# A change to a kernel

A Trainium2 kernel in raw Bass. Each change is traced through the code before it is run; then its result is given, and at the end why.

## The inputs

From the reference program:

~~~python
D_MODEL = 1024
BATCH = 1
SEQ = 512
DEPTH = 2
ATTN_HEAD_DIM = 64
ATTN_HEADS = D_MODEL // 128
ATTN_KV_HEADS = ATTN_HEADS // 4
ROPE_DIM = ATTN_HEAD_DIM // 4
ROPE_THETA = 500000.0
WINDOW = 128
ATTN_BLOCK = 128
MLSTM_HEAD_DIM = 128
MLSTM_HEADS = D_MODEL // 256
MLSTM_CHUNK = 64
CONV_WIDTH = 4
N_EXPERTS = 16
N_GROUPS = 4
EXPERTS_PER_GROUP = N_EXPERTS // N_GROUPS
TOP_K = 2
D_FF_EXPERT = D_MODEL // 2
MOE_BLOCK = 256
EPS = 1e-6
ATTN_Q_W = ATTN_HEADS * ATTN_HEAD_DIM
ATTN_KV_W = ATTN_KV_HEADS * ATTN_HEAD_DIM
MLSTM_W = MLSTM_HEADS * MLSTM_HEAD_DIM
IN_WIDTHS = (ATTN_Q_W, ATTN_KV_W, ATTN_KV_W, 2 * MLSTM_W, MLSTM_W, MLSTM_HEADS, MLSTM_HEADS, MLSTM_W, D_MODEL, D_MODEL)
D_IN = ATTN_Q_W + 2 * ATTN_KV_W + 4 * MLSTM_W + 2 * MLSTM_HEADS + 2 * D_MODEL
kernel_name = "hybrid_swa_mlstm_grouped_moe_trunk"
~~~

The reference program's inputs, by name, type and shape:

~~~text
x: float32 [1, 512, 1024]
c: float32 [1, 1024]
positions: int32 [1, 512]
ada_w: float32 [2, 1024, 6144]
ada_b: float32 [2, 6144]
norm_mix_w: float32 [2, 1024]
norm_ffn_w: float32 [2, 1024]
w_in: float32 [2, 1024, 4872]
b_igate: float32 [2, 4]
b_fgate: float32 [2, 4]
q_norm_w: float32 [2, 64]
k_norm_w: float32 [2, 64]
sinks: float32 [2, 8]
conv_w: float32 [2, 4, 1024]
conv_b: float32 [2, 1024]
mlstm_norm_w: float32 [2, 512]
w_attn_up: float32 [2, 512, 1024]
w_mlstm_up: float32 [2, 512, 1024]
w_out: float32 [2, 1024, 1024]
router_w: float32 [1024, 16]
router_bias: float32 [16]
w_gate: float32 [2, 16, 1024, 512]
w_up: float32 [2, 16, 1024, 512]
w_down: float32 [2, 16, 512, 1024]
~~~

## The kernel

This version passes the check below. Parts that the changes do not touch are left out, as marked.

~~~python
from contextlib import ExitStack
import numpy as np
import concourse.bass as bass
from concourse import mybir
ALU = mybir.AluOpType
ACT = mybir.ActivationFunctionType
F32 = mybir.dt.float32
BF16 = mybir.dt.bfloat16
I32 = mybir.dt.int32
U32 = mybir.dt.uint32
AX = mybir.AxisListType
P = 128
# ... lines 13 to 15 left out
MB = 64
# ... lines 17 to 50 left out
def trunk(nc, x, c, positions, ada_w, ada_b, norm_mix_w, norm_ffn_w, w_in, b_igate, b_fgate,
          q_norm_w, k_norm_w, sinks, conv_w, conv_b, mlstm_norm_w, w_attn_up, w_mlstm_up, w_out,
          router_w, router_bias, w_gate, w_up, w_down, out):
    _, S, D = x.shape
    DEPTH = ada_w.shape[0]
    NT = S // P
# ... lines 57 to 70 left out
    MAXB = (2 * S + E * (MB - 1)) // MB
    ROWS = (MAXB * MB + P - 1) // P * P
# ... lines 73 to 79 left out
    with ExitStack() as ctx:
# ... lines 81 to 121 left out
        xg = [mflat[0:MB, 0:D], mflat[MB:2 * MB, 0:D]]
        xT = mflat[:, 1024:1024 + KD * MB].rearrange("p (k r) -> p k r", k=KD)
        hsil = mflat[:, 1536:2048]
        hx = mflat[0:MB, 2048:2560]
        hxT = mflat[:, 2560:2560 + FC * MB].rearrange("p (k r) -> p k r", k=FC)
        yb = mflat[:, 3072:3584]
        kept = [mflat[:, 3584:4096], yb]
        picks = regU[:, 256:1024].rearrange("p (i n) -> p i n", i=NT)
        pick_part = [regP[:, 512 * k:512 * k + 512].rearrange("p (i a r) -> p i a r", i=NT, a=2) for k in range(2)]
        pickT = [regP[:, 512 * a:512 * a + 512] for a in range(2)]
# ... lines 132 to 146 left out
        idx = regU[0:MB, P:P + 32].bitcast(I32)
        idx_at = regU[0:MB, P + 32:P + 34].bitcast(I32)
# ... lines 149 to 155 left out
        ident = sb("ident", [P, P])
# ... lines 157 to 204 left out
        ps = [ctx.enter_context(nc.psum_tensor(f"bank{b}", [P, 512], F32)) for b in range(8)]
        kept_bank = [ps[0:2], ps[6:8], ps[2:4], ps[0:2]]
        pj = ps[0:2]
# ... lines 208 to 244 left out
        dve_step, pow_ask, pow_done = (lsem(n) for n in ("dve_step", "pow_ask", "pow_done"))
# ... lines 246 to 265 left out
        picks_step, picks_built, picks_turned, picks_taken, kept_ready, kept_read = (esem(n) for n in (
            "picks_step", "picks_built", "picks_turned", "picks_taken", "kept_ready", "kept_read"))
# ... lines 268 to 300 left out
        def ready(eng, name, i=0):
            g = GI[(name, i)]
            eng.wait_ge(pj_ready, g + 1)
            return pj[g % 2], pj_free[g % 2]
# ... lines 305 to 486 left out
        def _(pool):
# ... lines 488 to 500 left out
            po.memset(ident[:, :], 0.0)
# ... lines 502 to 504 left out
            po.affine_select(out=ident[:, :], in_=ident[:, :], compare_op=ALU.not_equal, fill=1.0, base=0,
# ... lines 506 to 514 left out
            for k in range(8):
                po.memset(thr[:, k:k + 1], float(MB * k) if k else -1.0)
# ... lines 517 to 577 left out
        def _(act):
# ... lines 579 to 584 left out
            def normalise(t, i):
                wait_head(act, head_pow, t, NT, i + 1)
                ac.activation(xn[:, i, :], xs[:, i, :], ACT.Copy, scale=rs[:, i:i + 1]).then_inc(head_xn, 1)
# ... lines 588 to 593 left out
            def head_rows(t):
                for j in range(HEAD_ADA):
# ... lines 596 to 598 left out
                    ac.activation(mrow[:, j % 2, :], pj[j % 2][:, :], ACT.Copy).then_inc(head_row, 1)
# ... lines 600 to 615 left out
            with act.Fori(0, DEPTH) as l:
                for i in range(NT):
                    bank, free = ready(act, "q", i)
                    ac.activation(qk_rows[:, i, 0:512], bank[:, :], ACT.Copy)
# ... lines 620 to 623 left out
                    ac.activation(qk_rows[:, i, 512:640], bank[:, 0:128], ACT.Copy)
                    ac.activation(v_rows[i], bank[:, 128:256], ACT.Copy)
# ... lines 626 to 630 left out
                ac.activation(gate_parts, bank[:, :], ACT.Copy).then_inc(gates_f, 1)
# ... lines 632 to 640 left out
                def conv_act(m):
# ... lines 642 to 644 left out
                    ac.activation(conv_u[:, m % 2, 3:515], bank[:, :], ACT.Copy).then_inc(conv_in, 1)
# ... lines 646 to 654 left out
                def qkT_evac(i):
                    bank, free = ready(act, "qT", i)
                    ac.activation(qkT[:, 0:4, P * i:P * i + P], bank[:, :].rearrange("p (c t) -> p c t", c=4), ACT.Copy).then_inc(free, 1)
                    bank, free = ready(act, "kT", i)
                    ac.activation(qkT[:, 4:6, P * i:P * i + P], bank[:, 0:256].rearrange("p (c t) -> p c t", c=2), ACT.Copy).then_inc(free, 1)
# ... lines 660 to 668 left out
                def att_pt(u):
# ... lines 670 to 673 left out
                    ac.activation(pT[:, u % 2, 1, :], att_t[1][:, :], ACT.Copy).then_inc(pt_evac, 1)
                def att_o(u):
                    n = u // HKV
                    act.wait_ge(o_ready, u // 2 + 1)
                    for g in range(HKV):
                        o4 = ps[6][64 * g:64 * g + 64, :].rearrange("p (a b t) -> p b a t", a=2, b=2)
                        for odd in range(2):
                            last = ac.activation(attn_o[64 * odd:64 * odd + 64, 2 * g:2 * g + 2, P * n:P * n + P], o4[:, odd], ACT.Copy)
                    last.then_inc(o_evac, 1)
                for s in range(16):
# ... lines 684 to 687 left out
                    elif s < 12:
# ... lines 689 to 692 left out
                        ac.activation(vaug[:, i, :, 0:DM], bank[:, :].rearrange("p (h n) -> p h n", h=HM), ACT.Copy).then_inc(free, 1)
# ... lines 694 to 713 left out
                for q in range(4):
                    ins = ac.activation(colR[:, :, q, :], bank[:, :].rearrange("p (i n) -> p i n", i=NT)[:, :, 32 * q:32 * q + HM], ACT.Copy)
                ins.then_inc(free, 1)
                act.wait_ge(free, GI[("rT", 0)] // 2 + 1)
                def m_act_a(u):
                    c_, h = u // HM, u % HM
                    act.wait_ge(ma_ready, u + 1)
                    if u >= 2:
                        act.wait_ge(mb_ready, u - 1)
                    b = 2 + u % 2
                    ac.activation(ke[:, u % 2, :], ps[b][:, 0:P], ACT.Copy, scale=colR[:, c_, 2, h:h + 1])
                    ac.activation(ex[:, u % 2, :], argm[:, h, P * c_:P * c_ + P], ACT.Exp, bias=colR[:, c_, 0, h:h + 1]).then_inc(ma_act, 1)
                def m_act_b(u):
                    c_, h = u // HM, u % HM
                    act.wait_ge(mb_ready, u + 1)
                    if c_ > 0:
                        if u >= HM + 2:
                            act.wait_ge(c_upd, u - 1)
                        ac.activation(icb[:, u % 2, :], ps[4 + u % 2][:, 256:256 + DM + 1], ACT.Copy,
                                      scale=colR[:, c_, 1, h:h + 1]).then_inc(ic_ready, 1)
                act.wait_ge(pj_free[GI[("mubc", HM - 1)] % 2], GI[("mubc", HM - 1)] // 2 + 1)
                act.wait_ge(pj_free[GI[("mubc", HM - 2)] % 2], GI[("mubc", HM - 2)] // 2 + 1)
                for j in range(8):
                    bank, free = ready(act, "ga", j)
                    ac.activation(merged[:, j, :], bank[:, :], ACT.Tanh, scale=0.5).then_inc(free, 1)
                    for u in (2 * j, 2 * j + 1):
                        m_act_a(u)
                        if u >= 1:
                            m_act_b(u - 1)
                m_act_b(15)
                for j in range(8):
                    bank, free = ready(act, "gb", j)
                    if j >= 2:
                        act.wait_ge(merged_ready, j - 1)
                    ac.activation(tb[:, j % 2, :], bank[:, :], ACT.Tanh, scale=0.5).then_inc(free, 1)
                for i in range(NT):
                    act.wait_ge(x_upd, 2 * i + 2)
                    if i:
                        act.wait_ge(ffn_sq, i)
                    ac.activation(squares, xs[:, i, :], ACT.Square, accum_out=ss[:, 4 + i:5 + i]).then_inc(ffn_sq, 1)
                    act.wait_ge(xt_there, 2 * i + 1)
                    ac.activation(xtile[:, 0:4, :].rearrange("p k t -> p (k t)"), ps[4][:, :], ACT.Copy).then_inc(xt_low, 1)
                    act.wait_ge(rl_there, i + 1)
                    ac.activation(rl_rows, ps[6][:, 0:P], ACT.Copy).then_inc(rl_taken, 1)
                    act.wait_ge(xn_ready, i + 1)
                    act.dma_start(xlin[P * i:P * i + P, :], xn[:, i, :]).then_inc(rows_out, 16)
                act.wait_ge(z_there, 1)
                ac.activation(rt[:, 0:64], logit, ACT.Exp, scale=-1.0).then_inc(z_there, 1)
                act.wait_ge(first_rows, 1)
                ac.activation(xg[0][:, 0:512], ps[3][0:MB, :], ACT.Copy).then_inc(first_low, 1)
                def xt_act():
                    for k in range(0, KD, 2):
                        last = ac.activation(xT[:, k, :], ps[2][:, MB * k:MB * k + MB], ACT.Identity,
                                             scale=A2[:, k:k + 1], bias=modc[:, 24 + k:25 + k])
                    last.then_inc(xt_evac_a, 1)
                def silu_():
                    ac.activation(hsil[64:P, :], ps[3][0:64, :], ACT.Silu).then_inc(sil_ready, 1)
                def h_evac():
                    ac.activation(hxT[:, :, :].rearrange("p k r -> p (k r)"), ps[4][:, 0:FC * MB], ACT.Copy).then_inc(ht_evac, 1)
                def store_rows(b):
                    wait_reg(act, y_taken, b + 2)
                    for h in range(2):
                        act.dma_start(yd[bass.ds(b * MB, MB), 512 * h:512 * h + 512], yb[64 * h:64 * h + 64, :]).then_inc(y_out, 16)
                wait_reg(act, moe_cleared, l + 1)
                act.wait_ge(xt_ready, 1)
                xt_act()
                act.wait_ge(tables, 1)
                nb = ac.value_load(tabs[0:1, 47:48], min_val=E, max_val=MAXB)
                start_experts(act, l)
                nb2 = ac.value_load(tabs[0:1, 49:50], min_val=E - 2, max_val=MAXB - 2)
                act.wait_ge(gu_ready, 1)
                silu_()
                act.wait_ge(xt_ready, 2)
                xt_act()
                act.wait_ge(ht_ready, 1)
                h_evac()
                with act.Fori(0, nb2) as b:
                    act.wait_ge(gu_ready, b + 2)
                    silu_()
                    act.wait_ge(xt_ready, b + 3)
                    xt_act()
                    act.wait_ge(ht_ready, b + 2)
                    h_evac()
                    store_rows(b)
                act.wait_ge(gu_ready, nb)
                silu_()
                act.wait_ge(xt_ready, nb + 1)
# ... lines 801 to 806 stand in the diff
                        act.wait_ge(combined, i + 1)
                        square(l + 1, i)
                        wait_head(act, head_sq, l + 1, NT, i + 1)
                    normalise(l + 1, 0)
                    normalise(l + 1, 1)
                    wait_reg(act, mod_ready, l + 2)
                    h1_evac(0)
                    h1_evac(1)
                    for i in range(2, NT):
                        act.wait_ge(combined, i + 1)
                        square(l + 1, i)
                        wait_head(act, head_sq, l + 1, NT, i + 1)
                        normalise(l + 1, i)
                act.sem_inc(moe_done, 1)
        @block.tensor
        def _(pe):
            te = nc.tensor
            pe.wait_ge(c_in, 16)
            pe.wait_ge(pool_const, 2)
            te.transpose(ps[2][:, 0:KD], crow, ident[0:KD, 0:KD]).then_inc(c_cols, 1)
            pe.wait_ge(act_const, 1)
            pe.wait_ge(dve_const, 2)
            def paired_sums(bank, rows):
                for q in range(4):
                    ins = te.matmul(bank[:, q:q + 1], paired(rows, q), ones[:, 0:1], start=True, stop=True)
                return ins
            def column_sums(bank, rows):
                for q in range(4):
                    ins = te.matmul(bank[:, q:q + 1], rows[:, P * q:P * q + P], ones[:, 0:1], start=True, stop=True)
                return ins
            def param_columns(t):
                wait_head(pe, params_in, t, 7 * 16, 7 * 16)
                for r in range(2):
                    te.transpose(ps[7][:, P + 16 * r:P + 16 * r + 12], prm2.rearrange("t (p r) -> t r p", r=2)[:, r, :], ident[0:12, 0:12])
                te.transpose(ps[7][:, 0:68], prm, ident[0:68, 0:68]).then_inc(param_cols, 1)
            def head_mods():
                for j in range(HEAD_ADA + 1):
                    if j < HEAD_ADA:
                        pe.wait_ge(head_in[j], 16)
                        if j >= 2:
                            pe.wait_ge(head_row, j - 1)
                        w = head_w[j]
                        for k in range(KD):
                            g = k % 4
                            ins = te.matmul(pj[j % 2][32 * g:32 * g + 32, :], cz[:, k, :], w[:, k, :], start=(k < 4), stop=(k >= 4))
                        ins.then_inc(head_sum, 1)
                    if j >= 1:
                        pe.wait_ge(head_row, j)
                        if j >= 3:
                            pe.wait_ge(head_read, j - 1)
                        column_sums(ps[2 + (j - 1) % 2], mrow[:, (j - 1) % 2, :]).then_inc(head_bc, 1)
            param_columns(0)
            pe.wait_ge(head_read, 1)
            head_mods()
            pe.sem_inc(moe_done, 1)
            with pe.Fori(0, DEPTH) as l:
                start_layer(pe, l)
                def take(name, i=0):
                    g = GI[(name, i)]
                    if g >= 2:
                        pe.wait_ge(pj_free[g % 2], g // 2)
                    return pj[g % 2]
                def mod_sum(n):
                    summed(pe, n)
                    if n >= 2:
                        pe.wait_ge(ada_read, n - 1)
                    if STREAM[n][1] in (4, 5, 10, 11):
                        ins = te.matmul(ada_bank(n), ones[:, :], sum_buf(n), start=True, stop=True)
                    elif STREAM[n][0]:
                        ins = column_sums(ada_bank(n), sum_buf(n))
                    else:
                        ins = paired_sums(ada_bank(n), sum_buf(n))
                    ins.then_inc(ada_total, 1)
                def h1_transposes(i):
                    wait_reg(pe, head_xn, l * NT + i + 1)
                    if i >= 2:
                        pe.wait_ge(h1_low, i - 1)
                        pe.wait_ge(h1_high, i - 1)
                    for k in range(KD):
                        ins = te.transpose(h1_bank(i, k // 4)[:, P * (k % 4):P * (k % 4) + P], xn[:, i, P * k:P * k + P], ident[:, :])
# ... lines 887 to 921 left out
                def qk_transposes(i):
                    pe.wait_ge(qk_ready, i + 1)
                    for name, c0, n in (("qT", 0, 4), ("kT", 4, 2)):
                        bank = take(name, i)
                        for m in range(n):
                            ins = te.transpose(bank[:, P * m:P * m + P], qk_rows[:, i, P * (c0 + m):P * (c0 + m) + P], ident[:, :])
# ... lines 928 to 948 left out
                def att_ptrans(u):
# ... lines 950 to 953 left out
                    for kb in range(0 if n else 1, 2):
                        for h in range(4):
                            ins = te.transpose(att_t[kb][:, P * h:P * h + P], prob[:, u % 2, h, P * kb:P * kb + P], ident[:, :])
# ... lines 957 to 987 left out
                for i in range(NT):
                    ins = te.transpose(bank[:, P * i:P * i + P], rstack[:, P * i:P * i + P], ident[:, :])
                ins.then_inc(pj_ready, 1)
                for h in range(HM):
                    bank = take("mubc", h)
                    te.matmul(bank[:, :], ident[0:HM, h:h + 1].to_broadcast([HM, P]), rows4[:, 5, :], start=True, stop=True).then_inc(pj_ready, 1)
                bank = take("dec")
                for h in range(HM):
                    ins = te.matmul(bank[:, 4 * h:4 * h + 4], ident[0:HM, h:h + 1].to_broadcast([HM, P]), g16[:, 24:28], start=True, stop=True)
# ... lines 997 to 1001 left out
                def m_a(u):
# ... lines 1003 to 1008 left out
                    te.transpose(ps[b][:, 0:P], kf, ident[:, :])
# ... lines 1010 to 1035 left out
                for i in range(NT):
                    pe.wait_ge(hm_ready, i + 1)
                    bank = take("hmT", i)
                    for h in range(HM):
                        ins = te.transpose(bank[:, P * h:P * h + P], mo_t[:, i, P * h:P * h + P], ident[:, :])
                    ins.then_inc(pj_ready, 1)
                for j in range(8):
                    if j >= 2:
                        feature_group("gb", j, hT, 8, 512)
                    if j == 0:
                        for g in (GI[("hmT", NT - 1)], GI[("hmT", NT - 2)]):
                            pe.wait_ge(pj_free[g % 2], g // 2 + 1)
                    feature_group("yb", j, hmT, 4, D)
                    mod_sum(N_HALVED + j)
                pe.wait_ge(merged_ready, 8)
                def x_tile(i):
                    if i:
                        pe.wait_ge(xt_low, i)
                        pe.wait_ge(xt_high, i)
                    for k in range(KD):
                        if k % 4 == 0:
                            pe.wait_ge(x_upd, 2 * i + k // 4 + 1)
                        ins = te.transpose(ps[4 + k // 4][:, P * (k % 4):P * (k % 4) + P], paired(xs[:, i, :], k), ident[:, :])
                        if k % 4 == 3:
                            ins.then_inc(xt_there, 1)
                def logits(i):
                    pe.wait_ge(xt_low, i + 1)
                    pe.wait_ge(xt_high, i + 1)
                    if i:
                        pe.wait_ge(rl_taken, i)
                    for k in range(KD):
                        g = k % 4
                        ins = te.matmul(ps[6][32 * g:32 * g + 32, 0:P], rwa[:, k, :], xtile[:, k, :], start=(k < 4), stop=(k >= 4))
                    ins.then_inc(rl_there, 1)
                def by_token(i):
                    pe.wait_ge(rl_taken, i + 1)
                    pe.wait_ge(lg_taken, i + 1)
                    te.matmul(ps[7][:, E * i:E * i + E], rl_rows, fold[:, :], start=True, stop=True).then_inc(lg_there, 1)
                for i in range(NT):
                    for h in range(2):
                        if h == 0 and i == 0:
                            arrived(pe, "wo0")
                            arrived(pe, "wo1")
                        if i == 1 and h == 0:
                            mod_sum(len(STREAM) - 1)
                            pe.wait_ge(rw_folded, 1)
                            for k in range(KD):
                                ins = te.matmul(ps[7][:, E * NT:E * NT + E], modc[:, 24 + k:25 + k].to_broadcast([P, P]), rwz[:, k, 0:E],
                                                start=(k == 0), stop=(k == KD - 1))
                            ins.then_inc(lb_there, 1)
                        if i and h == 1:
                            x_tile(i - 1)
                        bank = take("wo", 2 * i + h)
                        for k in range(KD):
                            ins = te.matmul(bank[:, :], merged[:, k, P * i:P * i + P],
                                            slot(f"wo{k // 4}", 4, D)[:, k % 4, 512 * h:512 * h + 512], start=(k == 0), stop=(k == KD - 1))
                        ins.then_inc(pj_ready, 1)
                    if i:
                        logits(i - 1)
                        by_token(i - 1)
                x_tile(NT - 1)
                logits(NT - 1)
                by_token(NT - 1)
                def keep_busy(n, bank):
                    for _ in range(n):
                        te.matmul(bank[:, 0:256], ident[:, :], mask[:, :], start=True, stop=True)
                keep_busy(11, ps[3])
                pe.wait_ge(routed, 1)
                bank = take("rank")
                for i in range(NT):
                    for j in range(i):
                        te.matmul(bank[:, E * i:E * i + E], onesb[:, :], Mb[:, j, :], start=(j == 0), stop=False)
                    te.matmul(bank[:, E * i:E * i + E], triu[:, :], Mb[:, i, :], start=(i == 0), stop=True)
                for j in range(NT):
                    ins = te.matmul(bank[:, E * NT:E * NT + E], onesb[:, :], Mb[:, j, :], start=(j == 0), stop=(j == NT - 1))
                ins.then_inc(pj_ready, 1)
                keep_busy(2, ps[3])
                pe.wait_ge(first_picked, 1)
                for i in range(NT):
                    for h in range(2):
# ... lines 1116 to 1121 stand in the diff
                                           ident[MB * p:MB * p + MB, MB * p:MB * p + MB])
                    ins.then_inc(xt_ready, 1)
                def gate_up(p):
                    for k in range(KD):
                        for part in range(2):
                            w = (gate_w, up_w)[part][p]
                            ins = te.matmul(ps[3][64 * part:64 * part + 64, :], xT[:, k, :], w[:, k, :], start=(k == 0), stop=(k == KD - 1))
                    ins.then_inc(gu_ready, 1)
                def h_transposes(b):
                    wait_reg(pe, hx_ready, b + 1)
                    for k in range(FC):
                        ins = te.transpose(ps[4][:, MB * k:MB * k + MB], hx[:, P * k:P * k + P], ident[0:MB, 0:MB])
                    ins.then_inc(ht_ready, 1)
                def down(p):
                    for k in range(FC):
                        for half in range(2):
                            ins = te.matmul(ps[5][64 * half:64 * half + 64, :], hxT[:, k, :], down_w[p][k][:, 512 * half:512 * half + 512],
                                            start=(k == 0), stop=(k == FC - 1))
                    ins.then_inc(y_ready, 1)
                def in_buffer(e, products, sems, each, held):
                    def there(p):
                        wait_reg(pe, sems[p], l * (held[p] * each[p]) + (e // BUF) * each[p] + each[p])
                        products(p)
                    with pe.If(e % BUF == 0):
                        there(0)
                    with pe.Else():
                        with pe.If(e % BUF == 1):
                            there(1)
                        with pe.Else():
                            there(2)
                wait_reg(pe, moe_cleared, l + 1)
                pe.wait_ge(first_low, 1)
                pe.wait_ge(first_high, 1)
                x_transposes(0)
                pe.wait_ge(inverse, 1)
# ... lines 1157 to 1162 stand in the diff
                gate_up(0)
                pe.wait_ge(tables, 1)
                nb = te.value_load(tabs[0:1, 47:48], min_val=E, max_val=MAXB)
                start_experts(pe, l)
                nb1 = te.value_load(tabs[0:1, 48:49], min_val=E - 1, max_val=MAXB - 1)
# ... lines 1168 to 1179 stand in the diff
                    pe.wait_ge(xt_evac_a, b + 2)
                    pe.wait_ge(xt_evac_d, b + 2)
                    in_buffer(e1, gate_up, w_gu, (32, 32, 32), (0, 0, 0))
                    with pe.If(b % 2 == 0):
                        wait_reg(pe, xg_in[0], rows_before[0] + (b // 2) * 16 + 16)
                        x_transposes(0)
                    with pe.Else():
                        wait_reg(pe, xg_in[1], rows_before[1] + (b // 2) * 16 + 32)
                        x_transposes(1)
                    pe.wait_ge(ht_evac, b + 1)
# ... lines 1190 to 1195 stand in the diff
                pe.wait_ge(y_taken, nb)
                last = (E - 1) % BUF
                wait_reg(pe, w_dn[last], (l + 1) * (HELD[last] * DN[last]))
                down(last)
                def kept_rows(i, a):
                    for h in range(2):
                        ins = te.matmul(kept_bank[i][h][:, :], pickT[(a + h) % 2][64 * h:64 * h + 64, P * i:P * i + P], kept[a][64 * h:64 * h + 64, :],
                                        start=(a == 0), stop=(a == 1))
                    if a == 1:
                        ins.then_inc(kept_ready, 1)
                pe.wait_ge(picks_taken, 1)
                kept_rows(0, 0)
                pe.wait_ge(y_taken, nb + 1)
                for i in range(NT):
                    if i:
                        if i == 3:
                            pe.wait_ge(kept_read, 1)
                        kept_rows(i, 0)
                    kept_rows(i, 1)
                pe.sem_inc(moe_done, 1)
        @block.vector
        def _(dve):
            ve = nc.vector
            cstep = [0]
            def clink(ins):
                cstep[0] += 1
                ins.then_inc(dve_step, 1)
                dve.wait_ge(dve_step, cstep[0])
            dve.wait_ge(pool_const, 2)
            clink(ve.tensor_tensor(fold[:, :], ident[:, 0:E], ident[:, 32:32 + E], ALU.add))
            clink(ve.tensor_tensor(fold[:, :], fold[:, :], ident[:, 64:64 + E], ALU.add))
            clink(ve.tensor_tensor(fold[:, :], fold[:, :], ident[:, 96:96 + E], ALU.add))
            clink(ve.memset(fold36[:, :], 0.0))
            ve.tensor_copy(fold36[:, 0:4], fold[:, 0:4])
            clink(ve.tensor_copy(fold36[:, 32:36], fold[:, 4:8]))
            ve.memset(g16[:, 0:1], 0.0)
            ve.memset(rows_seen, 0.0)
            ve.sem_inc(dve_const, 2)
            dve.wait_ge(act_const, 1)
            ve.sem_clear(dve_step)
            hn = [0]
            def hlink(ins):
                hn[0] += 1
                ins.then_inc(head_step, 1)
                dve.wait_ge(head_step, hn[0])
            def head_cols(t):
                wait_head(dve, param_cols, t, 1, 1)
                ve.tensor_copy(pc[:, 72:96].rearrange("p (m r) -> p m r", r=2),
                               ps[7][:, P:P + 32].rearrange("p (r m) -> p m r", r=2)[:, 0:12, :])
                hlink(ve.tensor_copy(pc[:, 0:68], ps[7][:, 0:68]))
            def head_mod(raw):
                hlink(ve.tensor_tensor(modc[:, 0:16], raw, pc[:, 52:68], ALU.add))
                hlink(ve.scalar_tensor_tensor(A1[:, :], modc[:, 8:16], 1.0, pc[:, 0:8], ALU.add, ALU.mult))
                ve.sem_inc(mod_ready, 1)
            head_cols(0)
            ve.sem_inc(head_read, 1)
            for j in range(HEAD_ADA):
                dve.wait_ge(head_bc, j + 1)
                hlink(ve.tensor_copy(modc[:, 4 * j:4 * j + 4], ps[2 + j % 2][:, 0:4]))
                ve.sem_inc(head_read, 1)
            head_mod(modc[:, 0:16])
            dve.sem_inc(moe_done, 1)
            def h1_evac(i):
                dve.wait_ge(h1_ready, 2 * i + 2)
                for k in range(4, KD):
                    ins = ve.tensor_scalar(hT[:, k, P * i:P * i + P], h1_bank(i, 1)[:, P * (k - 4):P * (k - 4) + P], A1[:, k:k + 1], modc[:, k:k + 1],
                                           ALU.mult, ALU.add)
                ins.then_inc(h1_high, 1)
            start_layer(dve, 0)
            h1_evac(0)
            h1_evac(1)
            dve.wait_ge(pos_in, 16)
            hlink(ve.tensor_copy(rt[:, 4:8], rt[:, 0:4].bitcast(I32)))
            inv = np.power(np.float32(THETA), -(np.arange(0, ROPE, 2, dtype=np.float32) / np.float32(ROPE)), dtype=np.float32)
            for f in range(HALF):
                ins = ve.tensor_scalar(rt[:, 64:96].rearrange("p (i f) -> p i f", f=HALF)[:, :, f], rt[:, 4:8], float(inv[f]), None, ALU.mult)
            hlink(ins)
            parts, rest = [], 2.0 * np.pi
            for bits in (8, 8, 8):
                e = np.floor(np.log2(rest)) - (bits - 1)
# ... lines 1276 to 1291 left out
            with dve.Fori(0, DEPTH) as l:
# ... lines 1293 to 1640 left out
                link(ve.scalar_tensor_tensor(by_token(cnt), base.unsqueeze(1).to_broadcast([P, NT, E]), float(MB), by_token(bank[:, 0:64]),
# ... lines 1642 to 1647 left out
                block, row = r(780, 2 * NT), r(788, 2 * NT)
                link(ve.tensor_scalar(block, r(772, 2 * NT), 1.0 / MB, 0.5 / MB - 0.5 - 1.0 / MB, ALU.mult, ALU.add))
                link(ve.tensor_scalar(block, block, BIG, None, ALU.add))
                link(ve.tensor_scalar(block, block, -BIG, None, ALU.add))
                link(ve.scalar_tensor_tensor(row, block, -float(MB), r(772, 2 * NT), ALU.mult, ALU.add))
                ve.scalar_tensor_tensor(in_block, io64[:, :].unsqueeze(1).to_broadcast([P, 2 * NT, 64]), 1.0,
                                        row.unsqueeze(2).to_broadcast([P, 2 * NT, 64]), ALU.add, ALU.is_equal)
                dve.wait_ge(first_rows, 1)
                ve.tensor_copy(xg[0][:, 512:D], ps[3][MB:P, :]).then_inc(first_high, 1)
                at_block, at_tile = of_block[:, :, 0:32], of_block[:, :, 32:64]
                link(ve.tensor_tensor(at_block, io64[:, 0:32].unsqueeze(1).to_broadcast([P, 2 * NT, 32]),
                                      block.unsqueeze(2).to_broadcast([P, 2 * NT, 32]), ALU.is_equal))
                link(ve.tensor_tensor(at_tile.rearrange("p (k i) b -> p k i b", k=2), at_block.rearrange("p (k i) b -> p k i b", k=2),
                                      io64[:, 0:NT].unsqueeze(1).unsqueeze(3).to_broadcast([P, 2, NT, 32]), ALU.mult))
                link(ve.tensor_scalar(at_block, at_block, pcol[:, 0:1], None, ALU.mult))
                ve.sem_inc(inverse, 1)
                def xt_dve():
                    for k in range(1, KD, 2):
                        last = ve.tensor_scalar(xT[:, k, :], ps[6][:, MB * k:MB * k + MB], A2[:, k:k + 1], modc[:, 24 + k:25 + k], ALU.mult, ALU.add)
                    last.then_inc(xt_evac_d, 1)
                wait_reg(dve, moe_cleared, l + 1)
                dve.wait_ge(xt_ready, 1)
                xt_dve()
                dve.wait_ge(idx_sum, 1)
                link(ve.tensor_copy(r(800, 32)[0:MB], ps[7][0:MB, P:P + 32]))
                link(ve.scalar_tensor_tensor(idx[:, :], ps[7][0:MB, P + 32:P + 64], float(P), r(800, 32)[0:MB], ALU.mult, ALU.add))
                ve.sem_inc(idx_there, 1)
                tb32, first = regP[0:1, 1152:1664], regP[0:1, 1664:1696]
                link(ve.tensor_tensor(tb32.rearrange("p (b e) -> p b e", e=E), cum[0:1, :].unsqueeze(1).to_broadcast([1, 32, E]),
                                      io64[0:1, 0:32].unsqueeze(2).to_broadcast([1, 32, E]), ALU.is_le))
                link(ve.tensor_reduce(first, tb32.rearrange("p (b e) -> p b e", e=E), AX.X, ALU.add))
                ve.tensor_copy(tabs[0:1, 0:32], first)
                ve.tensor_copy(tabs[0:1, 32:48], cum[0:1, :])
                ve.tensor_scalar(tabs[0:1, 49:50], cum[0:1, E - 1:E], 2.0, None, ALU.subtract)
                link(ve.tensor_scalar(tabs[0:1, 48:49], cum[0:1, E - 1:E], 1.0, None, ALU.subtract))
                link(ve.tensor_tensor(rows_seen[:, 0:2], rows_seen[:, 0:2], rows_seen[:, 2:4], ALU.add))
                link(ve.tensor_copy(tabs[0:1, 50:52], rows_seen[:, 0:2]))
                ve.sem_inc(tables, 1)
                half = rows_seen[:, 2:3]
                link(ve.tensor_scalar(half, cum[0:1, E - 1:E], 0.5, -0.25, ALU.mult, ALU.add))
                link(ve.tensor_scalar(half, half, BIG, None, ALU.add))
                link(ve.tensor_scalar(half, half, -BIG, None, ALU.add))
                link(ve.tensor_scalar(half, half, 16.0, None, ALU.mult))
                link(ve.tensor_scalar(rows_seen[:, 3:4], cum[0:1, E - 1:E], 16.0, None, ALU.mult))
                link(ve.tensor_tensor(rows_seen[:, 3:4], rows_seen[:, 3:4], half, ALU.subtract))
                for k, at in ((1, hi), (0, lo)):
                    ins = ve.tensor_scalar(slot_u[:, k, :], at, 1.0, None, ALU.subtract)
                link(ins)
                for k, at in enumerate((lo, hi)):
                    link(ve.tensor_tensor(by_token(big), by_token(ms), at.unsqueeze(2).to_broadcast([P, NT, E]), ALU.is_equal))
                    link(ve.tensor_tensor(big, big, s_, ALU.mult))
                    link(ve.tensor_reduce(wsel[:, k, :], by_token(big), AX.X, ALU.add))
                link(ve.tensor_tensor(red, wsel[:, 0, :], wsel[:, 1, :], ALU.add))
                link(ve.reciprocal(red, red))
                link(ve.tensor_tensor(wsel[:, :, :], wsel[:, :, :], red.unsqueeze(1).to_broadcast([P, 2, NT]), ALU.mult))
                start_experts(dve, l)
                nb = ve.value_load(tabs[0:1, 47:48], min_val=E, max_val=MAXB)
                nb1 = ve.value_load(tabs[0:1, 48:49], min_val=E - 1, max_val=MAXB - 1)
                nb2 = ve.value_load(tabs[0:1, 49:50], min_val=E - 2, max_val=MAXB - 2)
                def y_row(to):
                    ve.tensor_tensor(to, ps[5][:, :], g2bc[:, :], ALU.mult).then_inc(y_taken, 1)
                def h_row():
                    ve.tensor_tensor(hx, ps[3][64:P, :], hsil[64:P, :], ALU.mult).then_inc(hx_ready, 1)
                def build_picks():
                    ve.tensor_scalar(kept_from, cum[:, E - 1:E], float(MB), -2.0 * MB, ALU.mult, ALU.add).then_inc(picks_step, 1)
                    dve.wait_ge(picks_step, 1)
                    for k, at in enumerate((lo, hi)):
                        for a in range(2):
                            ve.tensor_scalar(kept_at[:, a, k, :], at, kept_from, 1.0 + MB * a, ALU.subtract, ALU.subtract)
                        ins = ve.scalar_tensor_tensor(wfar[:, k, :], at, kept_from, wsel[:, k, :], ALU.is_le, ALU.mult)
                    ins.then_inc(picks_step, 1)
                    dve.wait_ge(picks_step, 2)
                    for k in range(2):
                        for i in range(NT):
                            for a in range(2):
                                ins = ve.tensor_scalar(pick_part[k][:, i, a, :], io64[:, :], kept_at[:, a, k, i:i + 1], wsel[:, k, i:i + 1],
                                                       ALU.is_equal, ALU.mult)
                    ins.then_inc(picks_step, 1)
                    dve.wait_ge(picks_step, 3)
                    ve.tensor_tensor(picks[:, :, 0:P].rearrange("p i (a r) -> p i a r", a=2), pick_part[0], pick_part[1], ALU.add)
# ... lines 1728 to 1742 stand in the diff
                    h_row()
                    dve.wait_ge(xt_ready, b + 3)
                    xt_dve()
                    dve.wait_ge(y_ready, b + 1)
                    dve.wait_ge(y_out, b * 32 + 32)
                    y_row(yb)
                dve.wait_ge(sil_ready, nb)
                dve.wait_ge(ht_ready, nb1)
                h_row()
                dve.wait_ge(xt_ready, nb + 1)
                xt_dve()
                ve.sem_clear(head_step)
                hn[0] = 0
                def far(k, i):
                    dve.wait_ge(yg_in[k][i], l * 16 + 16)
                    hlink(ve.scalar_tensor_tensor(xs[:, i, :], yg[k][i], wfar[:, k, i:i + 1], xs[:, i, :], ALU.mult, ALU.add))
                def near(i):
                    dve.wait_ge(kept_ready, i + 1)
                    for h in range(2):
                        ins = ve.tensor_tensor(xs[:, i, 512 * h:512 * h + 512], xs[:, i, 512 * h:512 * h + 512], kept_bank[i][h][:, :], ALU.add)
                    hlink(ins)
                    ve.sem_inc(kept_read, 1)
                def last_row():
                    dve.wait_ge(y_ready, nb)
                    dve.wait_ge(y_out, nb2 * 32 + 32)
# ... lines 1768 to 1784 stand in the diff
                    head_mod(modn[:, :])
                    near(2)
                    near(3)
# ... lines 1788 to 1811 stand in the diff
                dve.sem_inc(moe_done, 1)
def program(nc, args):
    trunk(nc, *args)
_INS = ["x", "c", "positions", "ada_w", "ada_b", "norm_mix_w", "norm_ffn_w", "w_in", "b_igate", "b_fgate",
        "q_norm_w", "k_norm_w", "sinks", "conv_w", "conv_b", "mlstm_norm_w", "w_attn_up", "w_mlstm_up",
        "w_out", "router_w", "router_bias", "w_gate", "w_up", "w_down"]
def kernel(**inputs):
    import concourse.bacc as _bacc
    from concourse.bass_utils import run_bass_kernel_spmd as _run
    nc = _bacc.Bacc("TRN2", target_bir_lowering=False, num_devices=1)
    arrays, args = {}, []
    for name in _INS:
        a = np.ascontiguousarray(inputs[name])
        arrays[f"in_{name}_dram"] = a
        args.append(nc.dram_tensor(f"in_{name}_dram", a.shape, mybir.dt.from_np(a.dtype), kind="ExternalInput").ap())
    args.append(nc.dram_tensor("out_0_dram", inputs["x"].shape, F32, kind="ExternalOutput").ap())
    program(nc, args)
    r = _run(nc, [arrays], core_ids=[0])
    return r.results[0]["out_0_dram"]
~~~

## The check

Each version is built for the chip and then run in the instruction-level simulator with its race detector on. The run must end, and the outputs must be finite and agree with the reference within bounds. A version can fail by a data race, a semaphore race, a deadlock, NaN or inf, wrong values, a read of memory that it has not written, or a refusal by the build. The simulator fills memory that was never written with NaN and refuses most reads of bytes that still belong to an earlier tile. The race detector takes semaphore waits and drains, with what follows from them, as order. Queue order serves between TensorE's matmuls and transposes, except in the row-tile case below; on another engine it does not order a compute instruction's write after an earlier compute instruction's read, whatever the distance. It also counts as data races, when nothing orders them, two engines on one PSUM bank and 32-partition quadrant, reads included; two matmuls from different row tiles of one tiling mode into one bank and quadrant; and two Pool instructions in which different Q7 cores both read or both write the same 16 partitions, the cores being counted from each operand's start partition. A wait on an engine's compute instruction covers its earlier compute instructions. Most reads of SBUF or PSUM bytes last written under another tensor's name are refused, padding included.

## Change 1, to the kernel above

~~~diff
--- before.py
+++ after.py
@@ -801,6 +801,10 @@
                 xt_act()
                 act.wait_ge(ht_ready, nb)
                 h_evac()
+                act.wait_ge(picks_turned, 1)
+                for a in range(2):
+                    ins = ac.activation(pickT[a], ps[a][:, :], ACT.Copy)
+                ins.then_inc(picks_taken, 1)
                 with act.If(l < DEPTH - 1):
                     start_layer(act, l + 1)
                     for i in range(2):
@@ -1116,6 +1120,7 @@
                         ins = te.matmul(ps[3][64 * h:64 * h + 64, :], first_pick[:, i, :], xn[:, i, 512 * h:512 * h + 512],
                                         start=(i == 0), stop=(i == NT - 1))
                 ins.then_inc(first_rows, 1)
+                keep_busy(2, ps[5])
                 def x_transposes(p):
                     for k in range(KD):
                         ins = te.transpose(ps[(2, 6)[k % 2]][:, MB * k:MB * k + MB], xg[p][:, P * k:P * k + P],
@@ -1157,6 +1162,7 @@
                 for j in range(2 * NT):
                     ins = te.matmul(ps[7][0:MB, P:P + 64], in_block[:, j, :], of_block[:, j, :], start=(j == 0), stop=(j == 2 * NT - 1))
                 ins.then_inc(idx_sum, 1)
+                keep_busy(2, ps[5])
                 pe.wait_ge(xt_evac_a, 1)
                 pe.wait_ge(xt_evac_d, 1)
                 pe.wait_ge(w_gu[0], 32)
@@ -1168,12 +1174,9 @@
                 rows_before = [te.value_load(tabs[0:1, 50 + p:51 + p], min_val=0, max_val=DEPTH * 16 * (MAXB // 2 + 1)) for p in range(2)]
                 wait_reg(pe, xg_in[1], rows_before[1] + 16)
                 x_transposes(1)
-                pe.wait_ge(picks_built, 1)
-                for a in range(2):
-                    for i in range(NT):
-                        ins = te.transpose(ps[a][:, P * i:P * i + P], picks[:, i, MB * a:MB * a + P], ident[:, :])
-                ins.then_inc(picks_turned, 1)
+                keep_busy(2, ps[5])
                 h_transposes(0)
+                keep_busy(2, ps[5])
                 with pe.Fori(0, nb1) as b:
                     e1 = te.value_load(tabs[0:1, bass.ds(b + 1, 1)], min_val=0, max_val=E - 1)
                     e0 = te.value_load(tabs[0:1, bass.ds(b, 1)], min_val=0, max_val=E - 1)
@@ -1190,6 +1193,11 @@
                     pe.wait_ge(y_taken, b + 1)
                     in_buffer(e0, down, w_dn, DN, HELD)
                     h_transposes(b + 1)
+                pe.wait_ge(picks_built, 1)
+                for a in range(2):
+                    for i in range(NT):
+                        ins = te.transpose(ps[a][:, P * i:P * i + P], picks[:, i, MB * a:MB * a + P], ident[:, :])
+                ins.then_inc(picks_turned, 1)
                 with pe.If(l < DEPTH - 1):
                     param_columns(l + 1)
                 pe.wait_ge(ht_evac, nb)
@@ -1728,15 +1736,11 @@
                     ve.tensor_tensor(picks[:, :, P:P + MB], pick_part[0][:, :, 0, :], pick_part[1][:, :, 0, :], ALU.add).then_inc(picks_built, 1)
                 ve.sem_inc(y_taken, 1)
                 ve.sem_inc(y_out, 32)
-                build_picks()
                 dve.wait_ge(sil_ready, 1)
                 h_row()
                 dve.wait_ge(xt_ready, 2)
                 xt_dve()
-                dve.wait_ge(picks_turned, 1)
-                for a in range(2):
-                    ins = ve.tensor_copy(pickT[a], ps[a][:, :])
-                ins.then_inc(picks_taken, 1)
+                build_picks()
                 with dve.Fori(0, nb2) as b:
                     dve.wait_ge(sil_ready, b + 2)
                     dve.wait_ge(ht_ready, b + 1)
@@ -1768,17 +1772,16 @@
                     y_row(kept[1])
                 def whole():
                     ve.sem_inc(combined, 1)
-                far(0, 0)
                 dve.wait_ge(y_ready, nb1)
                 y_row(kept[0])
                 with dve.If(l < DEPTH - 1):
-                    hn[0] = 1
+                    hn[0] = 0
                     head_cols(l + 1)
+                    far(0, 0)
                     far(1, 0)
                     far(0, 1)
+                    last_row()
                     far(1, 1)
-                    last_row()
-                    far(0, 2)
                     for i in range(2):
                         near(i)
                         whole()
@@ -1788,24 +1791,24 @@
                     start_layer(dve, l + 1)
                     h1_evac(0)
                     h1_evac(1)
+                    far(0, 2)
                     far(1, 2)
                     whole()
                     far(0, 3)
                     far(1, 3)
                     whole()
                 with dve.If(l == DEPTH - 1):
-                    hn[0] = 1
+                    hn[0] = 0
+                    far(0, 0)
                     far(1, 0)
                     far(0, 1)
+                    last_row()
                     far(1, 1)
-                    last_row()
-                    far(0, 2)
                     for i in range(2):
                         near(i)
                         whole()
                     for i in range(2, NT):
-                        if i > 2:
-                            far(0, i)
+                        far(0, i)
                         far(1, i)
                         near(i)
                         whole()
~~~

### Trace

1. Hunks in order.
 - ACT, after its last `h_evac()`: waits `picks_turned` 1, copies `ps[0]`, `ps[1]` to `pickT[0..1]` (regP columns 0:1024), increments `picks_taken`.
 - PE: `keep_busy(2, ps[5])` after `first_rows`, after `idx_sum`, after `x_transposes(1)` and after `h_transposes(0)`.
 - PE: the pick transposes (`picks` in regU 256:1024 to `ps[0:2]`) move from before the block loop to after it.
 - DVE: `build_picks()` moves after the second `xt_dve()`; the DVE wait on `picks_turned` and its copies go.
 - DVE tail: `far(0, 0)`, `last_row()` and `far(0, 2)` move, and `hn[0]` restarts at 0 in both branches.

2. Does the first `keep_busy` hit a live reader of `ps[5]`? It writes columns 0:256 on all 128 partitions. The last printed user is `x_tile(3)`, whose k = 4..7 go to `ps[5]`. `logits(3)` then waits `xt_low` 4 and `xt_high` 4, so both evacuations are complete. PE reaches the new matmuls later in its own stream. The ACT read of `ps[4 + u % 2]` in `m_act_b` is far earlier, and `x_tile` had already overwritten that bank.

3. The other three `keep_busy` calls: the next reader of `ps[5]` is DVE `y_row`, behind `y_ready` 1, which only the first `down` increments. That `down` follows all eight dummy matmuls. Between two TensorE writes queue order serves, and both use full K = 128, so no different row tiles meet. The Trainium skill says `first_mm` clears the bits of its bank and quadrants; `down` starts each half with `start=(k == 0)`. Its halves sit on partitions 0:64 and 64:128, different quadrants, and the dummies accumulate nothing. Previous-layer reads of `ps[5]` by `last_row` ended before `kept_rows`, through `y_taken` nb+1.

4. Operands of `keep_busy`: `ident[:, :]` is [128,128] and `mask[:, :]` gives 256 columns, the shapes already used with `ps[3]` shortly before. Could `mask` be overwritten in between? Its declaration is left out. The printed writes between are to `xg`, `xT`, `hx`, `idx` and `tabs`, none named as the mask; this cannot be closed further.

5. Moved transposes. PE finishes trip b = nb1-1 with `h_transposes(nb1)`, so `ht_ready` is nb. Then `picks_built` 1 is awaited. DVE issues `build_picks()` before its loop, with waits only on its own `picks_step` 1, 2, 3, so the wait is met. Are `ps[0:2]` free? Inside the block loop the printed banks are 2, 3, 4, 5 and 6. The earlier user is `take("rank")`, read by DVE in the left-out and printed ranking lines before `build_picks`; the `picks_built` increment covers those earlier DVE instructions. No conflict appears.

6. Indices: `picks` is [128, 4, 192]; a = 0 reads 0:128 and a = 1 reads 64:192. Output slices are 4 × 128 = 512 columns, exactly one bank. Unchanged sizes.

7. ACT copy. `pickT` overlays `pick_part`, both regP 0:1024. Can ACT overwrite a part DVE still reads? The two adds read the parts, and the second carries `picks_built`; PE waits it, then raises `picks_turned`, which ACT awaits. The chain orders both the writes and reads. ACT reads fp32 PSUM, legal, and its output in SBUF is as before. The increment sits on the second activation and covers the first.

8. Consumer: PE waits `picks_taken` 1 before `kept_rows(0, 0)` writes `ps[0]`, `ps[1]` with K = 64. ACT's reads of these banks are thus complete, and `pickT` is visible. The count is one per layer, as before.

9. Is there a cycle? ACT at `picks_turned` needs PE past its loop. PE's last trip needs `y_taken` nb1, `ht_evac` nb1 and the evacuations nb: `y_taken` starts at 1 and DVE adds nb2 = nb-2, giving nb1. ACT supplies its evacuation and `ht_evac` in the loop and tail, all before the new wait except none that PE needs afterwards. ACT's last tail `h_evac` needs `ht_ready` nb, given at the end of PE's loop, and precedes the new wait. `store_rows(nb2-1)` needs `y_taken` nb2+1 = nb-1, present. After it PE needs `ht_evac` nb, already issued, and `y_taken` nb, from `y_row(kept[0])`. DVE gets there after `y_ready` nb1, incremented by the loop's last `down`. No cycle.

10. With the smallest case nb2 = E-2 = 14 the loops still run; a middle trip b = 5 has DVE waiting `sil_ready` 7, `ht_ready` 6, `xt_ready` 8, `y_ready` 6, and nothing there mentions the picks.

11. `build_picks` timing. It now writes regP 0:1024 and regU 256:1024 later, during PE's `h_transposes(0)` and after it. `idx` and `idx_at` lie at regU columns 128:162, and `tb32` at regP 1152:1664, disjoint. `lo`, `hi`, `wsel`, `cum` and `io64` have no printed writer between the two positions. Their full placement is left out.

12. Tail counting. `sem_clear(head_step)` and `hn[0] = 0` come before the tail. Formerly one `far` preceded the branch, hence 1. Now none does; `y_row` raises `y_taken` only. In the first branch `head_cols` waits 1, `far(0, 0)` 2, `far(1, 0)` 3, `far(0, 1)` 4, `far(1, 1)` 5, then `near(0)` 6. In the last-layer branch `far(0, 0)` waits 1. Both agree, and only one branch runs.

13. Bank 7: `head_cols` reads `ps[7]`, and `kept_rows(1, 0)` writes `ps[6:8]`. PE first waits `y_taken` nb+1, from `last_row`, which still follows `head_cols` on DVE. In the final layer there is no `param_columns`. Closed.

14. `last_row` now precedes `far(1, 1)`. It waits `y_ready` nb and `y_out` nb2*32+32. PE's `down(last)` needs `y_taken` nb and weights, no `far`. `kept[1]` is `yb`, and the full `y_out` count shows the stores have drained it. `ps[5]` was freed by the wait before `down(last)`.

15. Sums. Each `xs[:, i]` gets far 0, far 1 and near exactly once: tiles 0 and 1 in either branch; tile 2 in the first branch gets near, far 0, far 1; tile 3 the same; the last layer's loop now does `far(0, i)` for 2 and 3. Each is linked before the next, and `whole()` comes after all three. Fp32 addition order changes by rounding only.

16. Lifetime of `yg`. `far(0, 2)` moves past `start_layer(dve, l + 1)`. Does a next-layer load reuse `yg[0][2]` on a signal such as `y_taken`, `kept_read` or the first two `combined`? Those lines and the placement of `yg` are left out. `far(1, 2)`, `far(0, 3)` and `far(1, 3)` already stood there, but that says nothing certain of `yg[0][2]`. The same goes for `yg[1][1]` after `last_row`, though it still precedes the first `combined`.

17. Clearing: the waiters on `picks_turned` (ACT) and `picks_taken` (PE) pass before each engine's closing `moe_done` increment. The clearing code itself is left out; no printed clear lies between.

18. Weighing: no fault follows from printed lines. The riskiest new access is ACT's write of `pickT` over `pick_part`, closed by `act.wait_ge(picks_turned, 1)` behind `pe.wait_ge(picks_built, 1)`. Should it fail, a data race on a `yg` buffer or on regU/regP reuse would be likeliest. The forecast is a pass.

Verdict before the run: it passes the check (chance of passing: 77 in 100).

### Result

The version passed the check. It also gave the right result on a Trainium2 chip.

## Why change 1 passed

A near version failed with a data race:

~~~text
PsumBankConflict: PSUM bank conflict (core 0): DVE READ(bank0) and the earlier PE WRITE(bank0) both use PSUM bank 0, partitions 0-31, and nothing orders them: the earlier instruction is PE instruction #915 and engine DVE is only synchronized with PE instructions through #904.
Prior Instruction I-2841 :  PE Matmult out=[dt.float32@bank0_set:[[512, 128], [1, 256]]] in=[dt.float32@window_mask_set:[[256, 128], [1, 256]], dt.float32@ident_set:[[128, 128], [1, 128]]] start_tensor_calc=True stop_tensor_calc=True tile_size=(128, 128) tile_position=(0, 0) 
[cut]
~~~

From that version to this one:

~~~diff
--- before.py
+++ after.py
@@ -1121,5 +1121,5 @@
                                         start=(i == 0), stop=(i == NT - 1))
                 ins.then_inc(first_rows, 1)
-                keep_busy(2, pj[0])
+                keep_busy(2, ps[5])
                 def x_transposes(p):
                     for k in range(KD):
@@ -1163,5 +1163,5 @@
                     ins = te.matmul(ps[7][0:MB, P:P + 64], in_block[:, j, :], of_block[:, j, :], start=(j == 0), stop=(j == 2 * NT - 1))
                 ins.then_inc(idx_sum, 1)
-                keep_busy(2, pj[0])
+                keep_busy(2, ps[5])
                 pe.wait_ge(xt_evac_a, 1)
                 pe.wait_ge(xt_evac_d, 1)
@@ -1175,7 +1175,7 @@
                 wait_reg(pe, xg_in[1], rows_before[1] + 16)
                 x_transposes(1)
-                keep_busy(2, pj[0])
+                keep_busy(2, ps[5])
                 h_transposes(0)
-                keep_busy(2, pj[0])
+                keep_busy(2, ps[5])
                 with pe.Fori(0, nb1) as b:
                     e1 = te.value_load(tabs[0:1, bass.ds(b + 1, 1)], min_val=0, max_val=E - 1)
~~~

The added `keep_busy(2, ps[5])` matmuls write a PSUM bank, the first two likely while DVE is still ranking (the later ones follow PE's wait on `inverse`), so the bank must have no open reader. For `ps[5]` the last earlier writer is `x_tile(3)`. In `logits(3)`, PE waits `xt_low` 4 and `xt_high` 4, the evacuation counts, before going on. The next reader, `y_row`, waits `y_ready`, which only `down` raises after all eight dummies.

The near version wrote `pj[0]`, which is bank 0. Its message names PE #915, with output in bank 0 and inputs `window_mask` and `ident`, against a DVE read of bank 0 synchronized only through #904. Likely #904 is the last rank matmul: two dummies and eight first-row matmuls then lead to #915, the first dummy after `first_rows`. The DVE read is likely of the rank bank, as in `by_token(bank[:, 0:64])`; the message does not name it. PE's wait on `first_picked` evidently does not cover that read. The choice of `ps[5]` removes the conflict.

The rule is in the check, and the PSUM page of the Trainium skill says the same of hardware: two engines must be kept apart per bank and quadrant, and hardware does not arbitrate. The moved pick work stays ordered by `picks_built`, `picks_turned` and `picks_taken`.

The trace in hindsight. Steps 2 and 3 decided it, by tracing the earlier and later readers of `ps[5]`.

Step 3 is false in "ended before `kept_rows`": the wait on `y_taken` nb+1 stands after `kept_rows(0, 0)`; it still precedes the next layer. Step 4 is false in "The printed writes between are to `xg`, `xT`, `hx`, `idx` and `tabs`": `at_block`, `rows_seen`, `wsel` and others are written too.

Steps 4, 11, 16 and 17 rested on left-out placement or clearing lines. For this run the simulator pass settles the doubts over the mask, `yg` reuse and clears; the chip result was right as well. The recounted `y_taken`, `ht_ready` and `head_step` values agree.

To carry over. When filler matmuls are added to keep TensorE busy, check for their output bank that PE has waited for every earlier read by another engine, and that the next reader waits for a later matmul.
